# A change to a kernel

A Trainium2 kernel in raw Bass. Each change is traced through the code before it is run; then its result is given, and at the end why.

## The inputs

From the reference program:

~~~python
D_MODEL = 2048
BATCH = 1
SEQ = 256
DEPTH = 1
DEC_BATCH = 8
DEC_SEQ = 4
PAST_LEN = 1024
PAGE_SIZE = 128
D_MIX = D_MODEL
D_SSD = D_MIX // 2
SSD_HEAD_DIM = 64
SSD_HEADS = D_SSD // SSD_HEAD_DIM
SSD_GROUPS = 2
SSD_STATE = 128
SSD_CONV = 4
SSD_CHUNK = 128
CONV_DIM = D_SSD + 2 * SSD_GROUPS * SSD_STATE
D_ATT = D_MIX - D_SSD
ATT_HEAD_DIM = 128
ATT_HEADS = D_ATT // ATT_HEAD_DIM
Q_BLOCK = 128
SB_BIAS_INIT = -7.0
D_FF = 5632
FFN_CONV = 3
IN_DIM = D_SSD + CONV_DIM + SSD_HEADS + 3 * D_ATT
EPS = 1e-6
kernel_name = 'hybrid_ssd_stickbreak_convffn_step'
~~~

The reference program's inputs, by name, type and shape:

~~~text
x_prompt: float32 [1, 256, 2048]
x_sample: float32 [8, 4, 2048]
c_prompt: float32 [1, 2048]
c_sample: float32 [8, 2048]
cache_k: float32 [1, 80, 128, 8, 128]
cache_v: float32 [1, 80, 128, 8, 128]
page_table: int32 [8, 8]
state_ssm: float32 [1, 8, 16, 64, 128]
state_conv: float32 [1, 8, 3, 1536]
state_ffn_conv: float32 [1, 8, 2, 11264]
w_ada: float32 [1, 2048, 12288]
b_ada: float32 [1, 12288]
g_pre_mix: float32 [1, 2048]
g_post_mix: float32 [1, 2048]
g_pre_ffn: float32 [1, 2048]
g_post_ffn: float32 [1, 2048]
w_in: float32 [1, 2048, 5648]
conv_w: float32 [1, 4, 1536]
conv_b: float32 [1, 1536]
dt_bias: float32 [1, 16]
a_log: float32 [1, 16]
d_skip: float32 [1, 16]
g_ssd_norm: float32 [1, 1024]
sb_bias: float32 [1, 8]
w_out: float32 [1, 2048, 2048]
w_ffn_in: float32 [1, 2048, 11264]
ffn_conv_w: float32 [1, 3, 11264]
ffn_conv_b: float32 [1, 11264]
w_ffn_out: float32 [1, 5632, 2048]
~~~

## The kernel

This version passes the check below. Parts that the changes do not touch are left out, as marked.

~~~python
from contextlib import ExitStack
import concourse.bass as bass
from concourse import mybir
F32 = mybir.dt.float32
F32R = mybir.dt.float32r
I32 = mybir.dt.int32
ALU = mybir.AluOpType
ACT = mybir.ActivationFunctionType
ds = bass.ds
P = 128
SSD_CHUNK = 128
KCONV = 4
# ... lines 13 to 43 left out
class Ring:
    def __init__(self, kinds, turns, depths):
# ... lines 46 to 48 left out
        for u, kind in enumerate(kinds):
# ... lines 50 to 58 left out
def hybrid_step(nc, x_prompt, x_sample, c_prompt, c_sample, cache_k, cache_v, page_table, state_ssm, state_conv,
# ... lines 60 to 64 left out
    NB, LS, _ = x_sample.shape
    TS = NB * LS
    T = SEQ + TS
    NT = SEQ // P
    KC = DM // P
    _, _, HS, PD, NS = state_ssm.shape
    DSSD = HS * PD
    SC = DSSD // P
    CD = conv_w.shape[2]
    XC = CD // P
    G = (CD - DSSD) // (2 * NS)
# ... lines 76 to 87 left out
    COL_DT = DSSD + CD
# ... lines 89 to 114 left out
    with ctx:
        BASE = -(-nc.sbuf_base // 32) * 32
        at = lambda name, shape, off, dt=F32: nc.alloc_sbuf_tensor_at(name, shape, dt, offset=BASE + off)
        CH = T * 4
        UNIT = QC * GC * 4
        WREG = RING * UNIT
# ... lines 121 to 140 left out
        later = keep("later", [P, P])
        cmask = keep("cmask", [P, 3 * P])
        sel = keep("sel", [HS, SC, P])
        zbias = keep("zbias", [P, NPG, HA, LS])
        cs = keep("cs", [P, KC * NSEQ + 32])
        small = keep("small", [P, 4 + HA + SC + NSEQ])
        dtb, nega, dskip, eps = (small[0:n, i:i + 1] for i, n in enumerate((HS, HS, HS, P)))
        sbb, dskE = small[:, 4:4 + HA], small[:, 4 + HA:4 + HA + SC]
        fourth = small[:, 4 + HA + SC:]
        incl_s = keep("incl_s", [TS, TS])
        later_s = keep("later_s", [TS, TS])
        before_s = keep("before_s", [TS, TS])
        seq_of = keep("seq_of", [TS, NB])
        gainT = keep("gainT", [P, KC, NSEQ])
        rT = keep("rT", [P, T])
        ptab = keep("ptab", [1, NB * NPG], I32)
        dA_tok = keep("dA_tok", [P, NT + 1, HS])
        dt_tok = keep("dt_tok", [P, NT + 1, HS])
        dend_tok = keep("dend_tok", [P, NT + 2, HS])
        D = cur[0]
        room = nc.sbuf_usable_end - BASE - D
        assert room >= 99840 + CH, room
        rawx, wlox = at("rawx", [P, QC, GC], D + 91648), at("wlox", [P, QC, GC], D + 91648, F32R)
        whi_in = [at(f"whi_in{j}", [P, QC, GC], off, F32R)
                  for j, off in enumerate((D + 18432, D + 26624, DEPTHS[1] * UNIT))]
        hhi = at("hhi", [P, 2, QC, T], D, F32R)
        hlo = at("hlo", [P, 2, QC, T], D + 8 * CH, F32R)
        sq0 = at("sq0", [P, KC, T], D)
        proj = at("proj", [P, PC, T], D + 32 * CH)
        xrow = at("xrow", [P, NT + 1, DM], D + 32 * CH)
        vrow = at("vrow", [P, 6, P], D + 61440)
        crow = at("crow", [NSEQ, DM], D + 64512)
        frow = at("frow", [P, 11, P], D + 72704)
        srow = at("srow", [P, 3, P], D + 78336)
        hf = at("hf", [P, QC, T], D + 91648)
        wdt = at("wdt", [P, KC, HS], D + 87552)
        arow = at("arow", [P, GC], D + 89600)
        dtraw = at("dtraw", [HS, T], D + 99840)
        pages = at("pages", [P, PLACES, HA, DH], D)
        kstage = at("kstage", [P, NT + 1, DATT], 0)
        vtok = at("vtok", [P, NT + 1, DATT], D + 87552)
        kt_a, kt_b = (at(n, [P, 2, HA, P], off) for n, off in (("kt_a", WREG), ("kt_b", 22528)))
        oT = at("oT", [P, AC, T], WREG + 8192)
        pz = [at(f"pz{k}", [P, 3 * P], D + 78336 + 1536 * k) for k in range(2)]
        pa = [at(f"pa{k}", [P, 3 * P], D + 84480 + 1536 * k) for k in range(2)]
        psp = [at(f"psp{k}", [P, 3 * P], D + 33792 + 1536 * k) for k in range(2)]
        pw = [at(f"pw{k}", [P, 3 * P], D + 81408 + 1536 * k) for k in range(2)]
        o_new = at("o_new", [P, HA, TS], WREG + 25088)
        dz, da, dsp = (at(n, [P, NPG, HA, LS], WREG + 26624 + 1024 * i) for i, n in enumerate(("dz", "da", "dsp")))
        dw = at("dw", [P, 2, NPG, HA, LS], WREG + 18432)
        ccol = at("ccol", [P, 3, 27, 4], WREG + 26624)
        cout = at("cout", [27 * 4, 3, P], WREG + 26624 + 1536)
        zrow = at("zrow", [P, 2, P], WREG + 17408)
        later_pages = at("later_pages", [P, NPG, HA, LS], WREG + 21504)
        qmask = at("qmask", [P, HA * (HQ + LS)], WREG + 22528)
        orow = at("orow", [P, 2, P], D + 32768)
        sp_new = at("sp_new", [TS, HA, TS], WREG + 30848)
        xc = at("xc", [P, XC, T], D)
        xraw = at("xraw", [P, XC, T], 0)
        ctmp = at("ctmp", [P, XC, TS], 13824)
        dtT, dA_T, t1, t2, t3 = (at(n, [HS, T], 15360 + CH * i) for i, n in enumerate(("dtT", "dA_T", "t1", "t2", "t3")))
        xdt_tok = at("xdt_tok", [P, NT + 1, DSSD], D + 87552)
        xde_s = at("xde_s", [TS, DSSD], D + 26112)
        B_tok = at("B_tok", [P, NT + 1, G, NS], D + 33792)
        yoff_s = at("yoff_s", [P, SC, TS], D + 32256)
        xde = at("xde", [P, 3, DSSD], D + 46080)
        yT = at("yT", [P, SC, T], D + 59904)
        ohi = at("ohi", [P, AC, T], D + 69120, F32R)
        olo = at("olo", [P, AC, T], D + 78336, F32R)
        h0 = at("h0", [P, 3, SC, NS], D + 13824)
        h0T = [at(f"h0T{k}", [P, DSSD], off) for k, off in enumerate((D + 91648, D + 87552))]
        c_own = at("c_own", [P, NB, G, TS], WREG + 13312)
        ysrow = at("ysrow", [G * TS, DSSD // G], D + 55296)
        steps = [at(f"steps{k}", [P, 2, NT, P], WREG + 2048 * k) for k in range(2)]
        steps_s = at("steps_s", [TS, HS, TS], WREG + 4096)
        sco_s = at("sco_s", [TS, HS, TS], WREG + 24576)
        hnew = at("hnew", [P, 2, SC, NS], WREG)
        eaE = at("eaE", [P, SC, P + TS], WREG + 8192)
        cbm = at("cbm", [P, G, T], WREG + 28800)
        dec, sco = ([at(f"{n}{k}", [P, 2, NT, P], off) for k, off in enumerate(o)]
                    for n, o in (("dec", (D + 22016, D + 24064)), ("sco", (WREG + 20224, WREG + 22528))))
        h1T = at("h1T", [P, DSSD], D + 46080)
        acT = at("acT", [HS, T], WREG + 31104)
        bm_s = [at(f"bm_s{k}", [TS, G, NS], D + 30208 + 1024 * k) for k in range(2)]
        ytmp = at("ytmp", [P, SC, P], WREG + 15616)
        rg = at("rg", [P, G, T], D + 55296)
        sq1 = at("sq1", [P, SC, T], D + 46080)
        yhi = at("yhi", [P, SC, T], D, F32R)
        ylo = at("ylo", [P, SC, T], D + SC * CH, F32R)
        mT = at("mT", [P, KC, T], D + 16 * CH)
        sq2 = at("sq2", [P, KC, T], D + 32 * CH)
        h2f = at("h2f", [P, KC, T], D + 48 * CH)
        h2hi = at("h2hi", [P, KC, T], D, F32R)
        h2lo = at("h2lo", [P, KC, T], D + 16 * CH, F32R)
        fT = at("fT", [P, KC, T], D + 32 * CH)
        UP = SEQ + KFFN - 1 + NB * (LS + KFFN - 1)
        ghi = at("ghi", [P, MC, T], D + 55296, F32R)
        glo = at("glo", [P, MC, T], D + 59904, F32R)
        fw = at("fw", [P, 4, 2, MC], D + 64512)
        ug = at("ug", [P, MC, UP], D + 73728)
        uv = at("uv", [P, MC, UP], D + 78624)
        cg = at("cg", [P, MC, UP], D + 83520)
        cv = at("cv", [P, MC, UP], D + 88416)
        pcol = at("pcol", [P, 2 * FC, 2], D + 93312)
        gt = at("gt", [P, MC, T], D + 94016)
        x2tok = at("x2tok", [P, NT + 1, DM], D)
        fcomp = at("fcomp", [P, 11, P], D + 24576)
        FREE = ring.slot[len(ring.slot) - RING - 1]
        fstage = at("fstage", [P, 11, P], FREE * UNIT)
        ghi2 = at("ghi2", [P, MC, T], D + 65856, F32R)
        glo2 = at("glo2", [P, MC, T], D + 30208, F32R)
        fpstage = at("fpstage", [2 * FC, 2, P], D + 35840)
        fsq = at("fsq", [P, 2, T], D + 98624)
        fsum = at("fsum", [P, T], D + 64640)
        rtok = at("rtok", [P, NT + 2], D + 65792)
        gtok = at("gtok", [P, NT + 1, DM - GC], D + 73728)
        gf = at("gf", [P, 4, T], D + 94016)
        ps = ctx.enter_context(nc.psum_tensor("ps", [P, 8, 512], F32))
        def sem(name):
            return ctx.enter_context(nc.semaphore(name))
        raw_full = [sem(f"raw_full{j}") for j in range(DEPTHS[0])]
        hi_ready, lo_ready, w_used = sem("hi_ready"), sem("lo_ready"), sem("w_used")
        pair_full, pair_act, pair_dve = sem("pair_full"), sem("pair_act"), sem("pair_dve")
        ada_row, fold_full, mod_ready = sem("ada_row"), sem("fold_full"), sem("mod_ready")
        in_c, in_vec, in_ctx, in_x, in_misc = (sem(n) for n in ("in_c", "in_vec", "in_ctx", "in_x", "in_misc"))
        consts = sem("consts")
        pool_c, act_c, dve_c = sem("pool_c"), sem("act_c"), sem("dve_c")
        rows_T = sem("rows_T")
        rows_out, ctx_out = sem("rows_out"), sem("ctx_out")
        x_T, x_out = sem("x_T"), sem("x_out")
        c_ready = sem("c_ready")
        sq_ready, sum_ready, root_ready = sem("sq_ready"), sem("sum_ready"), sem("root_ready")
        xr_ready, hp_ready, hs_ready = sem("xr_ready"), sem("hp_ready"), sem("hs_ready")
        h_hi, h_lo = sem("h_hi"), sem("h_lo")
        dt_full, dt_out = sem("dt_full"), sem("dt_out")
        tok_full, ktok_out, vtok_out, tok_dma = sem("tok_full"), sem("ktok_out"), sem("vtok_out"), sem("tok_dma")
        ccol_ready, ccol_T, ccol_out, ccol_dma = sem("ccol_ready"), sem("ccol_T"), sem("ccol_out"), sem("ccol_dma")
        z_full, z_e, z_sp, tail_full, w_e, w_ready, o_full, o_out = (
            sem(n) for n in ("z_full", "z_e", "z_sp", "tail_full", "w_e", "w_ready", "o_full", "o_out"))
        z_na = sem("z_na")
# ... lines 281 to 292 left out
        h0_full = [sem(f"h0_full{j}") for j in range(3)]
        h0T_full, h0T_out, bm_ready, hn_full, hn_out, ys_full = (
            sem(n) for n in ("h0T_full", "h0T_out", "bm_ready", "hn_full", "hn_out", "ys_full"))
# ... lines 296 to 305 left out
        (dt_na, dt_act, dA_full, dA_ready, ac_full, ac_out, ac_exp, eaE_made,
         acE_full, xdt_full, xdt_out, B_full, bh_out, cbm_made, xde_made, yo_full, yo_out,
         z_silu, y_gated, ysq_ready, y_normed, f_add) = (
            sem(n) for n in ("dt_na", "dt_act", "dA_full", "dA_ready", "ac_full", "ac_out",
                             "ac_exp", "eaE_made", "acE_full", "xdt_full", "xdt_out", "B_full",
                             "bh_out", "cbm_made", "xde_made", "yo_full", "yo_out",
# ... lines 312 to 366 left out
            return wlo[:, ring.slot[u]]
        def high_of(g):
            return whi_in[g % HIGH][:] if g < QUARTERS * PROJ_GROUPS else whi[:, (2 * g + 1) % HIGH]
        def keys_of(n):
            return (kt_a, kt_b)[n % 4 // 2][:, n % 2]
        def smp(ap):
            return ap[:, :, SEQ:T].rearrange("p n (b t) -> p n b t", b=NB)
        def up_units(r, s):
            return BEFORE_FFN + RING * (2 * r + s + max(r - 1, 0))
        def down_units(r):
            return up_units(r + 1, 1) + RING if r + 1 < FC // MC else up_units(r, 1) + 2 * RING
        ADDED = 4 * (FC // MC - 1)
        PARTS = (slice(0, 2), slice(2, 4), slice(4, 8), slice(8, 12), slice(12, 16))
        block = ctx.enter_context(nc.Block())
        @block.sync
        def _(sp):
            pos = Place()
            def load(src):
                u = pos.u
                if ring.free[u]:
                    sp.wait_ge(w_used, ring.free[u])
                sp.dma_start(landed_at(u), src).then_inc(raw_full[ring.slot[u]], 16)
                pos.u += 1
            def rows(w, j, col):
                return w[j * QC * P:(j + 1) * QC * P, ds(col, GC)].rearrange("(q p) n -> p q n", p=P)
            def ada():
                group, j = divmod(pos.ada, RING)
                load(rows(w_ada_v, j, ADA_ORDER[group] * GC))
                pos.ada += 1
            for i in range(FIRST):
                ada()
            for kind in MIXER:
                if kind == "a":
                    ada()
                else:
                    q, g = product_of(pos.g)
                    load(rows(w_in_v, q, g * GC if g < ZX_GROUPS else COL_Q + (g - ZX_GROUPS) * GC))
                    pos.g += 1
            sp.wait_ge(w_used, BEFORE_OUT)
            sp.wait_ge(in_misc, 16 * 6)
            for i, (kind, n) in enumerate(PAGE_ORDER):
                place = PAGE_PLACE[i]
                if place in PAGE_PLACE[:i]:
                    old, last = PAGE_ORDER[max(j for j in range(i) if PAGE_PLACE[j] == place)]
                    if old == "k":
                        sp.wait_ge(kT_full, 2 * (last + 1))
                    else:
                        sp.wait_ge(page_summed, last + 1)
                pg = sp.value_load(ptab[0:1, n:n + 1], min_val=0, max_val=NPOOL - 1)
                cache = cache_k if kind == "k" else cache_v
                sp.dma_start(pages[:, place], cache[0][ds(pg, 1)].rearrange("o k h d -> (o k) h d"))\
                    .then_inc(page_full[place], 16)
            sp.wait_ge(page_summed, NPAGES - 2)
            sp.wait_ge(tok_dma, 16 * 6)
            def mixing(kinds):
                for kind in kinds:
                    if kind == "a":
                        ada()
                    else:
                        q, g = product_of(pos.g)
                        load(rows(w_out_v, q, g * GC))
                        pos.g += 1
            for b in range(NB):
                if b == 2:
                    sp.wait_ge(silu_done, 1)
                    sp.wait_ge(dA_full, 1)
                    mixing(OUTPUT[:EARLY])
# ... lines 434 to 439 stand in the diff
            for half in range(2):
                sp.wait_ge(hn_dma[half], 16 * (NB // 2))
            mixing(OUTPUT[EARLY:])
            def fo(r):
                for n in range(RING):
                    load(w_fo_v[r * GC:(r + 1) * GC, n * GC:(n + 1) * GC].rearrange("(q p) n -> p q n", p=P))
            def round_(r, out):
                for s in range(2):
                    for j in range(RING):
                        load(rows(w_fi_v, j, r * GC + s * DFF))
                if out:
                    fo(r - 1)
            for r in range(FC // MC):
                round_(r, r > 0)
            fo(FC // MC - 1)
            for n in range(2 * NT + 2):
                t, late = divmod(n, 2)
                cols = slice(DM - GC, DM) if late else slice(0, DM - GC)
                sp.wait_ge(y_ready, n + 1)
                if t < NT:
                    sp.dma_start(y_prompt[0, t * P:(t + 1) * P, cols], x2tok[:, t, cols]).then_inc(y_dma, 16)
                else:
                    sp.dma_start(y_sample.rearrange("b t d -> (b t) d")[:, cols], x2tok[0:TS, t, cols]).then_inc(y_dma, 16)
            sp.wait_ge(y_dma, 16 * (2 * NT + 2))
        @block.gpsimd
        def _(pool):
            c = Count(pool, pool_c)
            ge, fill = ALU.is_ge, 0.0
            pool.memset(cs[:], 0.0).then_inc(consts, 1)
            for m, v in ((ident, 0.0), (fourth, 0.0), (ones, 1.0), (incl, 1.0), (later, 1.0), (cmask, 1.0), (sel, 1.0), (incl_s, 1.0),
                         (later_s, 1.0), (before_s, 1.0), (seq_of, 1.0)):
                c.mark(pool.memset(m[:], v))
            c.settle()
            def keep_where(m, pattern, base, cm):
                c.mark(pool.affine_select(out=m, in_=m, compare_op=ge, fill=fill, base=base, pattern=pattern,
                                          channel_multiplier=cm))
            c.mark(pool.affine_select(out=ident[:], in_=ident[:], compare_op=ALU.not_equal, fill=1.0, base=0,
                                      pattern=[[-1, P]], channel_multiplier=1))
            def place(first):
                c.mark(pool.affine_select(out=fourth[:], in_=fourth[:], compare_op=ALU.not_equal, fill=1.0, base=-first,
                                          pattern=[[-1, NSEQ]], channel_multiplier=1))
            place(0)
            keep_where(incl[:], [[1, P]], 0, -1)
            keep_where(later[:], [[-1, P]], -1, 1)
            keep_where(cmask[:, 0:P], [[1, P]], -1, -1)
            keep_where(cmask[:, 2 * P:3 * P], [[1, P]], -1, -1)
            keep_where(sel[:], [[P, SC], [1, P]], 0, -PD)
            keep_where(incl_s[:], [[1, TS]], 0, -1)
            keep_where(later_s[:], [[-1, TS]], -1, 1)
            keep_where(before_s[:], [[1, TS]], -1, -1)
            keep_where(seq_of[:], [[-LS, NB]], 0, 1)
            c.settle()
            keep_where(sel[:], [[-P, SC], [-1, P]], PD - 1, PD)
            place(32)
            keep_where(incl_s[:], [[-LS, NB], [0, LS]], 0, 1)
            keep_where(later_s[:], [[-LS, NB], [0, LS]], 0, 1)
            keep_where(before_s[:], [[-LS, NB], [0, LS]], 0, 1)
            keep_where(seq_of[:], [[LS, NB]], LS - 1, -1)
            c.settle()
            place(64)
            keep_where(incl_s[:], [[LS, NB], [0, LS]], LS - 1, -1)
            keep_where(later_s[:], [[LS, NB], [0, LS]], LS - 1, -1)
            keep_where(before_s[:], [[LS, NB], [0, LS]], LS - 1, -1)
            c.settle()
            place(96)
            c.settle()
            c.link(pool.memset(eps[:], EPS))
# ... lines 507 to 544 left out
            pool.wait_ge(yo_out, 2)
            pool.dma_start(ssm_prompt[0, 0].rearrange("(c a) d n -> (a d) c n", a=P // PD), hnew[:, 1]).then_inc(ssm_dma, 16)
            for b in range(NB):
                pool.wait_ge(hn_out, b + 1)
                pool.dma_start(ssm_sample[0, b].rearrange("(c a) d n -> (a d) c n", a=P // PD), hnew[:, b % 2])\
# ... lines 550 to 588 left out
        def _(pe):
# ... lines 590 to 670 left out
            def sums(sq, chunks, bank):
                for n, k in enumerate(chunks):
# ... lines 673 to 773 left out
            def tail(k):
                pe.wait_ge(z_sp, k + 1)
                o, sp = ps[:, 6], psp[k % 2]
# ... lines 777 to 779 left out
                else:
                    mm(o[:, 0:3 * P], later[:], sp[:], start=True, stop=True)
                    i = mm(o[:, P:2 * P], ones[:], sp[:, 2 * P:3 * P], start=False, stop=True, skip_group_check=True)
# ... lines 783 to 942 left out
                if n == NPAGES + 8:
                    b_rows()
            pe.wait_ge(xdt_out, 3)
            pe.wait_ge(cbm_made, 1)
            def first_state():
                pe.wait_ge(bh_out, 1)
                pe.wait_ge(xde_made, 1)
                for g in range(G):
                    i = mm(ps[:, 6 + g, :], B_tok[:, 0, g, :], xde[:, 0, g * GCH * P:(g + 1) * GCH * P], start=True, stop=True)
                i.then_inc(yo_full, 1)
            def decays_of(bank, chunks):
                pe.wait_ge(bh_out, 2)
                for c in chunks:
                    i = mm(ps[:, bank, (c % 3) * (P + TS):(c % 3 + 1) * (P + TS)], sel[:, c, :], acT[:, P:T], start=True, stop=True)
                i.then_inc(acE_full, 1)
            def decay_sums(c):
                pe.wait_ge(steps_ready, c + 1 + (c >= 2))
                if c >= 2:
                    pe.wait_ge(dec_ready, c - 1 + (c >= 4))
                mm(ps[:, 4 * (c % 2), :], later[:], steps[c % 2][:].rearrange("p a t i -> p (a t i)"),
                   start=True, stop=True).then_inc(seg_full, 1)
            def sample_sums():
                pe.wait_ge(steps_ready, 3)
                mm(ps[0:TS, 1, :], later_s[:], steps_s[:].rearrange("p h i -> p (h i)"), start=True, stop=True)\
                    .then_inc(seg_full, 1)
            def y_diag(c):
                pe.wait_ge(sco_ready, c + 1 + (c >= 4))
                if c >= 2:
                    pe.wait_ge(yd_out, c - 1)
                for t in range(NT):
                    for a in range(2):
                        h = 2 * c + a
                        i = mm(ps[a * PD:(a + 1) * PD, 2 + c % 2, t * P:(t + 1) * P], xdt_tok[:, t, h * PD:(h + 1) * PD],
                               sco[c % 2][:, a, t, :], start=True, stop=True)
                i.then_inc(yd_full, 1)
            def y_samples():
                pe.wait_ge(sco_ready, 5)
                for c in range(SC):
                    for a in range(2):
                        h = 2 * c + a
                        i = mm(ps[a * PD:(a + 1) * PD, 1, c * TS:(c + 1) * TS], xdt_tok[0:TS, NT, h * PD:(h + 1) * PD],
                               sco_s[:, h, :], start=True, stop=True)
                i.then_inc(yd_full, 1)
            decay_sums(0)
            decay_sums(1)
            sample_sums()
            first_state()
            for c in range(SC):
                if c + 2 < SC:
                    decay_sums(c + 2)
                y_diag(c)
                if c == 1:
                    decays_of(6, range(0, 3))
                    decays_of(7, range(3, 6))
                if c == 3:
                    pe.wait_ge(eaE_made, 1)
                    decays_of(6, range(6, SC))
            y_samples()
            pe.wait_ge(eaE_made, 3)
            for c in range(SC):
                i = mm(ps[:, 4 + c // 4, (c % 4) * P:(c % 4 + 1) * P], h1T[:, c * P:(c + 1) * P],
                       xc[:, SC + G + c // GCH, P:2 * P], start=True, stop=True)
            i.then_inc(yo_full, 1)
            for c in range(SC):
                o = ps[:, 6 + c // 4, (c % 4) * P:(c % 4 + 1) * P]
                mm(o, xde[:, 1, c * P:(c + 1) * P], B_tok[:, 0, c // GCH, :], start=True, stop=False)
# ... lines 1009 to 1015 stand in the diff
                    pe.wait_ge(h0T_out, b)
# ... lines 1017 to 1033 stand in the diff
                           start=(b == 0), stop=(b == NB - 1), skip_group_check=True)
                i.then_inc(ys_full, 1)
            pe.wait_ge(ysrow_out, 1)
            for c in range(SC):
                g = c // GCH
                i = mm(ps[:, g, (c % GCH) * TS:(c % GCH + 1) * TS], ysrow[g * TS:(g + 1) * TS, (c % GCH) * P:(c % GCH + 1) * P],
                       ident[g * TS:(g + 1) * TS, g * TS:(g + 1) * TS], start=True, stop=True)
            i.then_inc(ys_T_full, 1)
            pe.wait_ge(hn_out, NB)
            pe.wait_ge(ov_lo, 2)
            for kind in OUTPUT:
                if kind == "a":
                    if pos.ada == FIRST + MIXER.count("a"):
                        pe.wait_ge(root_ready, 1 + G)
                    ada()
                else:
                    n = pos.g - QUARTERS * PROJ_GROUPS
                    if n == 2 * OUT_GROUPS:
                        pe.wait_ge(y_lo, 1)
                    product(lambda k: (yhi[:, k, :], ylo[:, k, :]) if k < SC else (ohi[:, k - SC, :], olo[:, k - SC, :]))
                    if n == 0:
                        pe.wait_ge(ysq_ready, 1)
                        for g in range(G):
                            sums(sq1, range(g * GCH, (g + 1) * GCH), 6 + g)
            fold()
            pe.wait_ge(pair_dve, ALL_DVE)
            norm_sums(sq2)
            norm_sums(sq2)
            def by_rows(bank0, xs, first, last):
                u, g = pos.u, pos.g
                low, high = low_of(u), high_of(g)
                pe.wait_ge(lo_ready, g + 1)
                for q in range(QC):
                    if q % 2 == 0:
                        pe.wait_ge(h_lo, 4 + q // 2 + 1)
                    xh, xl = xs(q)
                    for m in range(MC):
                        o, cols = ps[:, bank0 + m, 0:T], slice(m * P, (m + 1) * P)
                        mm(o, high[:, q, cols], xh, start=(q == 0), stop=False)
                        mm(o, high[:, q, cols], xl, start=False, stop=False)
                        i = mm(o, low[:, q, cols], xh, start=False, stop=False)
                i.then_inc(w_used, 1)
                pos.u += 1
                pos.g += 1
            def up(r, s):
                out0 = r if isinstance(r, int) else 2
                if out0 >= 2:
                    pe.wait_ge(f_add, 4 * r - 5 + s)
                elif r == 1:
                    pe.wait_ge(f_u, s + 1)
                for j in range(RING):
                    if r + s == 0 and j:
                        pe.wait_ge(h_lo, 4 + j + 2)
                    (by_rows if r + s + j == 0 else unit3)(4 * s, lambda q: (h2hi[:, j * QC + q, :], h2lo[:, j * QC + q, :]), j == 0, j == RING - 1)
            def down(r, last=False):
                pe.wait_ge(f_lo, r + 1)
                for n in range(4):
                    if n < 2:
                        if last:
                            pe.wait_ge(f_add, 4 * r - 1 + n)
                        else:
                            pe.wait_ge(f_u, 2 * r + 3 + n)
                    else:
                        pe.wait_ge(f_add, 4 * r + n - 1)
                    unit3(4 * (n % 2), lambda q: (ghi[:, q, :], glo[:, q, :]), True, True)
            ROUNDS = FC // MC
            up(0, 0)
# ... lines 1101 to 1171 left out
        def _(act):
# ... lines 1173 to 1201 left out
            def modulate(f, hi_, shift, part):
                n, p = modulated[0] + 1, part.start // QC
                act.wait_ge(xr_ready, n)
                for j, k in enumerate(range(part.start, part.stop)):
# ... lines 1206 to 1319 left out
            for n in range(LAST_SLOT):
# ... lines 1321 to 1351 left out
                if n == NPAGES + 8:
                    act.wait_ge(B_full, 2)
                    fn(B_tok[:, 0:2], ps[:, 6, :].rearrange("p (t g n) -> p t g n", t=2, g=G), ACT.Copy)
                    fn(B_tok[0:TS, 2], ps[0:TS, 7, 0:G * NS].rearrange("p (g n) -> p g n", g=G), ACT.Copy).then_inc(bh_out, 1)
# ... lines 1356 to 1363 left out
            for k in range(SC):
# ... lines 1365 to 1368 left out
                if k == 1:
                    act.wait_ge(seg_full, 3)
                    fn(sco_s[:].rearrange("p h i -> p (h i)"), ps[0:TS, 1, :], ACT.Exp).then_inc(dec_ready, 1)
                    act.wait_ge(yo_full, 1)
# ... lines 1373 to 1380 left out
            for b in range(NB):
                act.wait_ge(h0T_full, b + 1)
                if b >= 2:
                    act.wait_ge(ys_full, b - 1)
                fn(h0T[b % 2][:].rearrange("p (b x) -> p b x", b=2), ps[:, 0:2, :], ACT.Copy).then_inc(h0T_out, 1)
                if b in (1, 3):
                    act.wait_ge(yo_out, 1)
# ... lines 1388 to 1430 left out
            for p, chunks in enumerate(PARTS):
# ... lines 1432 to 1517 left out
        def _(dve):
            pos = Place()
            c = Count(dve, dve_c)
            tt, ts, stt, cp = dve.tensor_tensor, dve.tensor_scalar, dve.scalar_tensor_tensor, dve.tensor_copy
            MUL, ADD, SUB, MIN, MAX = ALU.mult, ALU.add, ALU.subtract, ALU.min, ALU.max
            dve.wait_ge(consts, 3)
            def vectors():
                dve.wait_ge(rows_T, 2)
                cp(vecT[:, 0, :], ps[:, 2, 0:P])
                cp(vecT[:, 1, 0:V_GS + SC], ps[:, 2, P:P + V_GS + SC]).then_inc(rows_out, 1)
            def contexts():
# ... lines 1529 to 1531 left out
                cp(rows[:, 8:11], ps[:, 1, 0:3 * P].rearrange("p (c r g) -> p c r g", c=3, g=8))
                for g in range(4):
                    cp(xpad[:, 3 * g:3 * g + 3, :, 0:KCONV - 1],
                       ps[:, 3, 0:288].rearrange("p (c b k g) -> p g c b k", c=3, b=NB, g=4)[:, g])
                cp(vecT[:, 2:6, 0:2 * FC], ps[:, 4, :].rearrange("p (v k) -> p v k", v=4)[:, :, 0:2 * FC]).then_inc(rows_out, 1)
# ... lines 1537 to 1542 left out
            def rows_of():
                pos.ada += 1
                dve.wait_ge(w_used, ring.ada[RING * pos.ada - 1] + 1)
                cp(arow[:], ps[:, 7, :]).then_inc(ada_row, 1)
# ... lines 1547 to 1582 left out
            def prepare(f, src, scale, shift, g, lo_, hi_, before):
# ... lines 1584 to 1594 left out
                for p, part in enumerate(PARTS):
# ... lines 1596 to 1616 left out
            def dt_part():
                dve.wait_ge(dt_full, dts[0] + 1)
                if dts[0] == 0:
                    cp(dtraw[:], ps[0:HS, 6, 0:T]).then_inc(dt_out, 1)
# ... lines 1621 to 1626 left out
            cp(xT[:, :, SEQ:T], ps[:, 0, :].rearrange("p (k w) -> p k w", k=KC)).then_inc(rows_out, 1)
            for g in range(4):
                dve.wait_ge(x_T, 6 + g)
                cp(xT[:, 4 * g:4 * g + 4, P:2 * P], ps[:, (5 + g) % 8, :].rearrange("p (m w) -> p m w", m=4)).then_inc(rows_out, 1)
            dve.wait_ge(sum_ready, 1)
            cp(rT[:], ps[:, 5, 0:T]).then_inc(rows_out, 1)
# ... lines 1633 to 1653 left out
            def conv_rows():
                dve.wait_ge(in_misc, 16 * 6)
                cp(zbias[:], sbb[:].unsqueeze(1).unsqueeze(3).to_broadcast([P, NPG, HA, LS]))
                dve.wait_ge(pair_dve, BY_DVE)
                dve.wait_ge(w_used, ring.gemm[QUARTERS * PROJ_GROUPS - 1] + 1)
                for g in range(4):
                    chunks = slice(XP + 3 * g, XP + 3 * g + 3)
                    cp(ccol[:, :, 0:3, g], proj[:, chunks, SEQ - 3:SEQ])
                    i = cp(ccol[:, :, 3:27, g].rearrange("p c (b k) -> p c b k", b=NB), smp(proj)[:, chunks, :, LS - 3:LS])
                i.then_inc(ccol_ready, 1)
                c.mark(cp(xpad[:, :, :, KCONV - 1:], smp(proj)[:, XP:XP + XC]))
# ... lines 1665 to 1681 left out
            for t in range(NT + 1):
# ... lines 1683 to 1685 left out
                cp(vtok[0:w, t, :].rearrange("p (b x) -> p b x", b=2), ps[0:w, 2 * (n % 4):2 * (n % 4) + 2, :])\
# ... lines 1687 to 1693 left out
            def z_of(k):
# ... lines 1695 to 1699 left out
                if k == 0:
                    c.link(ts(z, ps[0:TS, 6, 0:HT], SCALE, None, MUL))
                    c.link(tt(h_t(z), h_t(z), sbb[0:TS].unsqueeze(2).to_broadcast([TS, HA, TS]), ADD))
                else:
                    c.link(ts(z, ps[:, 6, 0:3 * P], SCALE, sbb[:, h:h + 1], MUL, ADD))
                stt(a, z, -1.0, z, MUL, MIN).then_inc(z_na, 1)
            def softplus(k):
                z, sp = extent(pz[k % 2], k), extent(psp[k % 2], k)
                dve.wait_ge(z_e, k + 1)
                c.link(stt(sp, z, 0.0, extent(pa[k % 2], k), MAX, ADD))
                c.link(tt(z, z, sp, SUB))
                if k == 0:
                    tt(sp_new[:], h_t(sp), mask_s, MUL).then_inc(z_sp, 1)
                else:
                    tt(edges(sp), edges(sp), edges(cmask[:]), MUL).then_inc(z_sp, 1)
# ... lines 1715 to 1725 left out
            def k_half(n):
# ... lines 1727 to 1729 left out
                cp(keys_of(n)[:, 4:8, :], ps[:, keys_bank(n, 1), :].rearrange("p (h x) -> p h x", h=4)).then_inc(kT_dve, 1)
# ... lines 1731 to 1733 left out
            def dt_raw():
                c.link(ts(t1[:], dtraw[:], dtb[:], None, ADD))
                stt(t2[:], t1[:], -1.0, t1[:], MUL, MIN).then_inc(dt_na, 1)
            def dt_soft(part):
                if part == 0:
                    dve.wait_ge(dt_act, 1)
                    c.link(ts(nega[:], nega[:], -1.0, None, MUL))
                    dve.wait_ge(dt_act, 3)
                    c.link(ts(t3[:], t2[:], 1.0, None, ADD))
                    c.link(ts(t3[:], t3[:], 1.0, None, SUB))
                    c.link(ts(dA_T[:], t3[:], 0.0, None, ALU.is_equal))
# ... lines 1745 to 1753 left out
                ts(dA_T[:], dtT[:], nega[:], None, MUL).then_inc(dt_na, 1)
            def conv_prompt_part(xs):
                for x in xs:
                    i = ts(xraw[:, x, 0:SEQ], proj[:, XP + x, 0:SEQ], cw(KCONV - 1, x), vecT[:, 1, V_CB + x:V_CB + x + 1], MUL, ADD)
# ... lines 1758 to 1784 left out
            def softplus_pages(b):
# ... lines 1786 to 1788 left out
                for d, src, dst in ((1, dsp, later_pages), (2, later_pages, da)):
                    c.mark(tt(dst[:, 0:NPG - d], src[:, 0:NPG - d], src[:, d:], ADD))
                    c.link(cp(dst[:, NPG - d:], src[:, NPG - d:]))
                tt(later_pages[:, 0:4], da[:, 0:4], da[:, 4:], ADD).then_inc(dn_suffix, 1)
                cp(later_pages[:, 4:], da[:, 4:]).then_inc(dn_suffix, 1)
# ... lines 1794 to 1835 left out
            dve.memset(ps[:, 4, 0:2 * P], 0.0)
            for n in range(LAST_SLOT):
                if n < NPAGES and not keys_by_act(n):
                    k_half(n)
                if n % NPG == 6 and 22 <= n:
                    summed((n - 22) // NPG)
                if head_at(n, 5) is not None:
                    masked(head_at(n, 5))
                if head_at(n, 2) is not None:
                    softplus(head_at(n, 2))
                if n == 9:
                    dve.wait_ge(ccol_dma, 32)
                if n % NPG == 1 and 9 <= n < NPAGES + 9:
                    scored((n - 9) // NPG)
                if n % NPG == 2 and 10 <= n < NPAGES + 10:
                    softplus_pages((n - 10) // NPG)
                if n % NPG == 4 and 12 <= n < NPAGES + 12:
                    log_weights((n - 12) // NPG)
                mixer_part(n)
                if n == 4:
                    dt_raw()
                if n in (8, 11, 13):
                    dt_soft((8, 11, 13).index(n))
                if head_at(n, 0) is not None:
                    z_of(head_at(n, 0))
                if head_at(n, 3) is not None:
                    logs_of(head_at(n, 3))
                if n == NPAGES + 3:
                    dve.wait_ge(ac_full, 1)
                    c.mark(cp(dskE[:], ps[:, 6, 0:SC]))
                if n == NPAGES + 3:
                    dve.wait_ge(dA_full, 1)
                    for rows, at_ in ((dA_tok, 0), (dt_tok, P)):
                        cp(rows[:, 0:NT, :].rearrange("p t h -> p (t h)"), ps[:, 2, at_:at_ + NT * HS])
                        i = cp(rows[0:TS, NT, :], ps[0:TS, 2, at_ + NT * HS:at_ + (NT + 1) * HS])
                    i.then_inc(dA_ready, 1)
                if n == NPAGES + 5:
                    dve.wait_ge(ac_full, 2)
                    cp(acT[:], ps[0:HS, 2, 192:192 + T]).then_inc(ac_out, 1)
                if n == NPAGES + 6:
                    state_inputs()
            dve.wait_ge(ov_hi, 2)
            tt(olo[:, :, SEQ:T], oT[:, :, SEQ:T], ohi[:, :, SEQ:T].bitcast(F32), SUB).then_inc(ov_lo, 1)
            tt(heads(xde_s[:]), heads(xdt_tok[0:TS, NT]), dend_tok[0:TS, 3, :].unsqueeze(2).to_broadcast([TS, HS, PD]), MUL)\
                .then_inc(xde_made, 1)
            def weigh(k):
                dve.wait_ge(dec_ready, k + 1 + (k >= 2))
                if k >= 2:
                    dve.wait_ge(yd_full, k - 1)
                pair = lambda a: a.rearrange("p a t i -> p a (t i)")
                tt(pair(sco[k % 2][:]), pair(dec[k % 2][:]), cbm[:, k // GCH, 0:SEQ].unsqueeze(1).to_broadcast([P, 2, SEQ]), MUL)\
                    .then_inc(sco_ready, 1)
            def weigh_samples():
                dve.wait_ge(dec_ready, 3)
                groups = sco_s[:].rearrange("p (g h) i -> p g h i", g=G)
                tt(groups, groups, cbm[0:TS, :, SEQ:T].unsqueeze(2).to_broadcast([TS, G, HS // G, TS]), MUL).then_inc(sco_ready, 1)
            def diag_out(k):
                dve.wait_ge(yd_full, k + 1)
                stt(yT[:, k, 0:SEQ], xc[:, k, 0:SEQ], dskE[:, k:k + 1], ps[:, 2 + k % 2, 0:SEQ], MUL, ADD).then_inc(yd_out, 1)
            dve.wait_ge(cbm_made, 1)
            for k in range(SC):
                weigh(k)
                if k + 2 < SC:
                    steps_of(k + 2)
                if k:
                    diag_out(k - 1)
                if k == 3:
# ... lines 1903 to 1909 stand in the diff
            dve.wait_ge(yd_out, SC + 1)
            dve.wait_ge(yo_full, 2)
# ... lines 1912 to 1929 stand in the diff
                if b == 1:
                    dve.wait_ge(ssm_dma, 16)
                if b >= 2:
                    dve.wait_ge(hn_dma[b % 2], 16 * (b // 2))
                for k in range(SC):
                    last_token = P + b * LS + LS - 1
                    i = stt(hnew[:, b % 2, k, :], h0[:, b % 3, k, :], eaE[:, k, last_token:last_token + 1],
                            ps[:, 2 + 4 * (b % 2) + k // 4, (k % 4) * P:(k % 4 + 1) * P], MUL, ADD)
                i.then_inc(hn_out, 1)
                if b in (2, 4):
                    lo()
            dve.wait_ge(ys_T_full, 1)
            c.link(tt(yoff_s[:].rearrange("p (g c) x -> p g c x", g=G), eaE[:, :, P:P + TS].rearrange("p (g c) x -> p g c x", g=G), ps[:, 0:G, 0:GCH * TS].rearrange("p g (c x) -> p g c x", c=GCH), MUL))
            c.link(tt(yT[:, :, SEQ:T], yT[:, :, SEQ:T], yoff_s[:], ADD))
            dve.wait_ge(z_silu, 1)
            tt(yT[:], yT[:], proj[:, ZP:ZP + SC, :], MUL).then_inc(y_gated, 1)
            dve.wait_ge(y_gated, 1)
            for g in range(G):
                i = normed(yT[:, g * GCH:(g + 1) * GCH], yT[:, g * GCH:(g + 1) * GCH], rg[:, g], GCH)
            i.then_inc(y_normed, 1)
            def branch_samples(p):
                part = slice(4 * p, 4 * p + 4)
                dve.wait_ge(g1_ready, 1)
                dve.wait_ge(sq_ready, 4 + p + 1)
                c.mark(tt(smp(mT)[:, part], smp(mT)[:, part], per_seq(gainT)[:, part], MUL))
            def sums_of_rows(n):
                dve.wait_ge(sum_ready, n)
                cp(rT[:], ps[:, 5, 0:T]).then_inc(rows_out, 1)
            def low_y():
                dve.wait_ge(y_normed, 1)
                dve.wait_ge(y_hi, 1)
                for k in range(SC):
                    i = stt(ylo[:, k, :], yT[:, k, :], vecT[:, 1, V_GS + k:V_GS + k + 1], yhi[:, k, :].bitcast(F32), MUL, SUB)
                i.then_inc(y_lo, 1)
            n, a = QUARTERS * PROJ_GROUPS, FIRST + MIXER.count("a")
            for kind in OUTPUT:
                if kind == "a":
                    ada(a)
                    a += 1
                else:
                    q, g = product_of(n)
                    if n == QUARTERS * PROJ_GROUPS + 2 * OUT_GROUPS:
                        gain(G1, V_POST_MIX, 0.0).then_inc(g1_ready, 1)
                    if q != 2:
                        for i in range(2):
                            from_psum(mT[:, MC * g + 2 * i:MC * g + 2 * i + 2, :], n, i)
                    if pos.g < QUARTERS * (PROJ_GROUPS + OUT_GROUPS):
                        lo()
                    if q == 1 and g:
                        branch_samples(g - 1)
                    if n == QUARTERS * PROJ_GROUPS + 1:
                        low_y()
                    n += 1
            mod_of()
            dve.wait_ge(mod_ready, 24)
            branch_samples(3)
            sums_of_rows(5)
            norms[0] += 1
            dve.wait_ge(root_ready, norms[0])
            c.link(dve.reciprocal(rT[:], rT[:]))
            dve.wait_ge(m_gained, 4)
            for p in range(4):
                part = slice(4 * p, 4 * p + 4)
                c.link(tt(mT[:, part], mT[:, part], rT[:].unsqueeze(1).to_broadcast([P, 4, T]), MUL))
                tt(xT[:, part], xT[:, part], mT[:, part], ADD).then_inc(x2_ready, 1)
            dve.wait_ge(x2_ready, 4)
            prepare(h2f, xT, SC2, SH2, V_PRE_FFN, h2lo, h2hi, 4)
            dve.wait_ge(g2, 1)
            def taps_of(r):
                cols = vecT[:, 2:6, 0:2 * FC].rearrange("p v (s k) -> p v s k", s=2)[:, :, :, ds(r * MC, MC)]
                c.link(cp(fw[:], cols))
            def conv(r, s):
# ... lines 2002 to 2005 left out
                for k in range(MC):
                    i = ts(o[:, k, 0:W], u[:, k, 2:UP], fw[:, 3, s, k:k + 1], fw[:, 0, s, k:k + 1], MUL, ADD)
# ... lines 2008 to 2074 left out
            def total(k):
                dve.wait_ge(sq_ready, 12 + k + 1)
                if k == 0:
                    cp(fsum[:], fsq[:, 0, :]).then_inc(tile_summed, 1)
# ... lines 2079 to 2081 left out
            def rows_of_gf(g):
                dve.wait_ge(gf_T, 4 * g + 4)
                cp(gtok[:, 0, g * GC:(g + 1) * GC], ps[:, 5, :]).then_inc(gf_out, 1)
                cp(gtok[0:TS, 2, g * GC:(g + 1) * GC], ps[0:TS, 7, :]).then_inc(gf_out, 1)
# ... lines 2086 to 2113 left out
def kernel(**inputs):
# ... lines 2115 to 2124 left out
    for i, shape in enumerate(_OUTS):
# ... lines 2126 to 2129 left out
~~~

## The check

Each version is built for the chip and then run in the instruction-level simulator with its race detector on. The run must end, and the outputs must be finite and agree with the reference within bounds. A version can fail by a data race, a semaphore race, a deadlock, NaN or inf, wrong values, a read of memory that it has not written, or a refusal by the build. The simulator fills memory that was never written with NaN and refuses most reads of bytes that still belong to an earlier tile.

## Change 1, to the kernel above

~~~diff
--- before.py
+++ after.py
@@ -434,6 +434,7 @@
                 if b == 2:
                     sp.wait_ge(yd_full, SC + 1)
                 if b >= 3:
+                    sp.wait_ge(h0T_full, b - 2)
                     sp.wait_ge(hn_out, b - 2)
                 sp.dma_start(h0[:, b % 3], state_ssm[0, b].rearrange("(c a) d n -> (a d) c n", a=P // PD))\
                     .then_inc(h0_full[b % 3], 16)
@@ -1009,7 +1010,6 @@
                 i = mm(o, xde[:, 2, c * P:(c + 1) * P], B_tok[:, 1, c // GCH, :], start=False, stop=True)
             i.then_inc(yo_full, 1)
             pe.wait_ge(yd_out, SC + 1)
-            pe.wait_ge(yo_out, 2)
             def state_T(b):
                 pe.wait_ge(h0_full[b % 3], 16 * (b // 3 + 1))
                 if b:
@@ -1017,17 +1017,24 @@
                 for c in range(SC):
                     i = tr(ps[:, c // 4, (c % 4) * P:(c % 4 + 1) * P], h0[:, b % 3, c, :], P)
                 i.then_inc(h0T_full, 1)
-            state_T(0)
-            for b in range(NB):
-                pe.wait_ge(bm_ready, b + 2)
+            def new_state(b):
+                pe.wait_ge(bm_ready, b + 1 + (b >= 2))
+                if b == 1:
+                    pe.wait_ge(yo_out, 2)
                 if b >= 2:
                     pe.wait_ge(hn_out, b - 1)
                 for c in range(SC):
                     i = mm(ps[:, 2 + 4 * (b % 2) + c // 4, (c % 4) * P:(c % 4 + 1) * P], xde_s[:, c * P:(c + 1) * P],
                            bm_s[b % 2][:, c // GCH, :], start=True, stop=True)
                 i.then_inc(hn_full, 1)
+            new_state(0)
+            for b in range(NB):
+                if b == 0:
+                    pe.wait_ge(yo_out, 1)
+                state_T(b)
                 if b + 1 < NB:
-                    state_T(b + 1)
+                    new_state(b + 1)
+                pe.wait_ge(bm_ready, 3)
                 pe.wait_ge(h0T_out, b + 1)
                 for g in range(G):
                     i = mm(ps[32 * g:32 * g + TS, 4 + g, :], c_own[:, b, g, :], h0T[b % 2][:, g * GCH * P:(g + 1) * GCH * P],
@@ -1903,7 +1910,12 @@
                     weigh_samples()
                 if k == 4:
                     c.mark(tt(yT[:, :, SEQ:T], xc[:, 0:SC, SEQ:T], dskE[:].unsqueeze(2).to_broadcast([P, SC, TS]), MUL))
+            def mask_b(b):
+                ts(bm_s[b % 2][:].rearrange("p g n -> p (g n)"), B_tok[0:TS, NT].rearrange("p g n -> p (g n)"),
+                   seq_of[:, b:b + 1], None, MUL).then_inc(bm_ready, 1)
             diag_out(SC - 1)
+            mask_b(0)
+            mask_b(1)
             dve.wait_ge(yd_full, SC + 1)
             c.settle()
             tt(yT[:, :, SEQ:T], yT[:, :, SEQ:T], ps[:, 1, 0:SC * TS].rearrange("p (c x) -> p c x", c=SC), ADD).then_inc(yd_out, 1)
@@ -1912,18 +1924,14 @@
             dve.wait_ge(eaE_made, 3)
             c.link(tt(ytmp[:], eaE[:, :, 0:P], ps[:, 4:6, :].rearrange("p b (c x) -> p (b c) x", c=4), MUL))
             tt(yT[:, :, P:2 * P], yT[:, :, P:2 * P], ytmp[:], ADD).then_inc(yo_out, 1)
-            dve.wait_ge(yo_full, 3)
-            cp(hnew[:, 1].rearrange("p (b c) n -> p b (c n)", b=2), ps[:, 6:8, :]).then_inc(yo_out, 1)
             c.link(dve.memset(c_own[:], 0.0))
             for b in range(NB):
                 i = cp(c_own[:, b, :, b * LS:(b + 1) * LS], xc[:, SC + G:SC + 2 * G, SEQ + b * LS:SEQ + (b + 1) * LS])
             i.then_inc(bm_ready, 1)
-            def mask_b(b):
-                ts(bm_s[b % 2][:].rearrange("p g n -> p (g n)"), B_tok[0:TS, NT].rearrange("p g n -> p (g n)"),
-                   seq_of[:, b:b + 1], None, MUL).then_inc(bm_ready, 1)
-            mask_b(0)
-            mask_b(1)
+            dve.wait_ge(yo_full, 3)
+            cp(hnew[:, 1].rearrange("p (b c) n -> p b (c n)", b=2), ps[:, 6:8, :]).then_inc(yo_out, 1)
             for b in range(NB):
+                dve.wait_ge(h0_full[b % 3], 16 * (b // 3 + 1))
                 dve.wait_ge(hn_full, b + 1)
                 if b + 2 < NB:
                     mask_b(b + 2)
~~~

### Trace

1. Hunks in order.
 - SP, b >= 3: `sp.wait_ge(h0T_full, b - 2)` joins the `hn_out` wait before the `h0` slot b % 3 is refilled.
 - PE: `pe.wait_ge(yo_out, 2)` leaves the head of the state block.
 - PE: `new_state(b)` (banks 2,3 or 6,7; `xde_s`, `bm_s`) now runs one trip ahead, with state_T(b) inside the loop (banks 0,1). Its `bm_ready` thresholds change, and a `bm_ready` 3 wait stands before the c_own matmuls (banks 4,5).
 - DVE: `mask_b(0)` and `mask_b(1)` move to right after `diag_out(SC - 1)`.
 - DVE: `c_own` is built before `yo_full` 3 and the `hnew[:, 1]` copy. The loop gains an `h0_full` wait.

2. Sizes: SC = 8, G = 2, NB = 8, TS = 32, T = 288, HS = 16, CH = 1152.

3. Does `bm_ready` still name the right producer? DVE increments: mask 0 gives 1, mask 1 gives 2, `c_own` gives 3, then mask 2..7 in the loop give 4..9. `b + 1 + (b >= 2)` gives 1, 2, 4, 5, ..., and 9 for b = 7. Each equals its mask's count. `pe.wait_ge(bm_ready, 3)` covers `c_own`. All increments shown come from DVE, in its strict FIFO, so no count can be met by another increment.

4. Are the inputs of the early masks ready? `B_tok[0:TS, 2]` is written by ACT with `.then_inc(bh_out, 1)`. PE waits `bh_out` 1 in first_state and 2 in decays_of at c == 1, then issues y_diag up to c = 7. `diag_out(7)` waits `yd_full` 8, which follows those waits; the Trainium skill's TensorE page has matmuls complete in program order. `seq_of` comes from the constants. The read is ordered.

5. Are the `bm_s` bytes free that early? They span D+30208 to D+32256. Neighbours: `xde_s` D+26112 to D+30208, `yoff_s` from D+32256, `dec` D+22016 to D+26112, `h0` D+13824 to D+26112, `xc` ends at D+13824, `B_tok` starts at D+33792. `pages` may cover the range; its PE readers precede y_diag in PE order, and `xde_s`, written still earlier, lies over the same kind of page bytes. No printed tile is live there.

6. Does new_state(0) write banks 2,3 too early? Their last readers are `diag_out(6)` and `diag_out(7)`. PE still waits `yd_out` 9, issued after both. `xde_s` was written by DVE before the weigh loop, so `bm_ready` 1 and `yd_out` 9 both follow it.

7. new_state(1) writes banks 6,7, holding the prompt state until the `hnew[:, 1]` copy. Inside it stands `if b == 1: pe.wait_ge(yo_out, 2)`, and that count is the copy's increment. new_state(2) waits `hn_out` 1 for banks 2,3; new_state(7) waits `hn_out` 6, which is trip 5's read of banks 6,7. All ordered.

8. state_T(0) writes banks 0,1. Bank 1 was last read by the `ps[:, 1, 0:SC * TS]` addition, which raises `yd_out` to 9. Bank 0 held decay_sums(6), read by ACT before dec_ready for k = 6, which weigh(6) awaited before y_diag(6). Later trips wait `h0T_out` b. The c_own matmuls write banks 4,5; DVE's `ytmp` read of them ends before `yo_out` 1, awaited at b == 0. The accumulation group in banks 4,5 is not touched by another start=True, since new_state and state_T use banks 2,3,6,7 and 0,1.

9. Is ACT's h0T write now early? `h0T` 0 and 1 lie at D+91648 and D+87552, inside `xdt_tok` (D+87552 to D+99840). ACT waits `h0T_full` 1, after y_diag and y_samples in PE order; `xde_s` was read out of it before that. PE has also issued the matmuls that consume `xde` 1 and 2, so their makers are finished with `xdt_tok`. Slot reuse still waits `ys_full` b - 1.

10. `h0` slots: hn_full(b) may now precede state_T(b), so DVE can no longer infer that h0 has landed. The added wait `16 * (b // 3 + 1)` covers it: b = 0 gives 16, b = 3 gives 32, b = 7 gives 48 on slot 1. Refill for b = 3 waits `h0T_full` 1 and `hn_out` 1; for b = 7, 5 and 5, meaning trip 4, the last user of slot 1. Both readers are covered, and their waits on the slot's semaphore pass before its next DMA. One DMA per semaphore is in flight, as the DMA page asks.

11. `c_own` spans WREG+13312 to WREG+15360. `eaE` ends at WREG+13312 and `ytmp` starts at WREG+15616. `oT` (WREG+8192 to WREG+17408) was consumed before `eaE` was written over it. The memset is linked before the copies, and moving it across `yo_full` 3 passes only PE work on `xde` and `B_tok`.

12. `hnew[:, 1]`: copy gives `yo_out` 2, Pool stores it, and DVE's b = 1 waits `ssm_dma` 16. Trip 0 writes only `hnew[:, 0]`. `yo_out` counts keep their meanings, 1 for `yT` and 2 for the copy.

13. Is there a cycle? PE: state 0 needs `bm_ready` 1 (no later PE work). T(0) needs `yo_out` 1, which needs `yo_full` 2, already issued. State 1 needs `yo_out` 2, which needs `yo_full` 3, already issued. c_own matmuls need `bm_ready` 3, placed before the DVE loop. Trip b = 1: state 2 needs `bm_ready` 4 and `hn_out` 1; DVE trip 0 needs h0 slot 0 and `hn_full` 1, both available. Trip b = 2: T(2) needs the third load, released by `yd_full` 9; state 3 needs `hn_out` 2, whose `ssm_dma` 16 follows `yo_out` 2. Trip b = 3: T(3) needs the load freed by T(0) and `hn_out` 1. Trip 6: state 7 needs `bm_ready` 9, given in DVE trip 5 after `hn_full` 6, and `hn_out` 6. Trip 7 adds no new_state. ACT's `yo_out` 1 wait is met early. The `lo()` calls at b = 2 and 4 keep their place; their bodies are left out, and the loads feeding them are issued before SP's third h0 load as before.

14. Weighing. The riskiest new access is DVE reading `h0[:, b % 3]` ahead of the transposes, with SP refilling behind; the new `h0_full` wait and the paired `h0T_full`/`hn_out` waits close it. Next come banks 6,7, closed by `yo_out` 2 inside new_state(1). Counts, bytes, banks and waits agree, so the forecast is a pass; the remaining doubt lies in left-out lines that might use the `bm_s` bytes.

Verdict before the run: it passes the check (chance of passing: 90 in 100).

### Result

The version failed with a data race.

~~~text
RaceCondition: Single-core race (core 0)
WRITE(rawx_77) without proper synchronization with prior op READ(h0T0_138) which is PE instruction #4599, but this WRITE is only synchronized with PE instructions through #4598. The current op is SDMA packets on HWDGE queue of SP (qSPDynamicHW) engines 0,1,2,3,4,5,6,7,8,9,10,11,12,13,14,15 (#261 on engine 0).
Prior Instruction I-8503 :  PE Matmult wait:S[h0T_out]>=7 out=[dt.float32@ps_set+2048:[[4096, 32], [1, 512]]] in=[dt.float32@h0T0_138_set:[[1024, 128], [1, 512]], dt.float32@c_own_140_set+384:[[512, 128], [1, 32]]] start_tensor_calc=False stop_tensor_calc=False tile_size=(128, 32) tile_position=(0, 0) 
Current Instruction I-2373 :  SP DMACopy wait:S[w_used]>=119 out=[dt.float32@rawx_77_set:[[2048, 128], [512, 4], [1, 512]]] in=[dt.float32@in_w_ada_dram_set+18884096:[[12288, 128], [1572864, 4], [1, 512]]] queue=qSPDynamicHW mode=Copy oob_is_err=True cce_op=AluOpType.bypass single_packet=False ant_dge_precooked=True  update:S[raw_full5]+=16
~~~

## Trying a fix

SP's load into `rawx` (D+91648 to D+99840) overwrites `h0T[0]` (D+91648 to D+95744) without waiting for a PE read of it. `h0T_out` 7 and offset 384 = 6 × 64 identify the c_own matmul of trip 6. The `w_used` 119 belongs to the load. Before `mixing(OUTPUT[EARLY:])`, SP waits only for `hn_dma`, hence `hn_out` 8 and `hn_full` 8. Formerly new_state(7) followed the trip 6 c_own matmuls, so this sufficed. The change calls `new_state(b + 1)` before them; `hn_full` 8 reaches only the preceding instruction, #4598. SP needs `ys_full` 7, which trip 6 raises after both groups. Waiting at the loads retains the early state matmuls. Trip 7 reads `h0T[1]`, which ends where `rawx` starts.

~~~diff
--- before.py
+++ after.py
@@ -441,4 +441,5 @@
             for half in range(2):
                 sp.wait_ge(hn_dma[half], 16 * (NB // 2))
+            sp.wait_ge(ys_full, NB - 1)
             mixing(OUTPUT[EARLY:])
             def fo(r):
~~~

`ys_full` 7 completes both last reads of `h0T[0]` before SP writes `rawx`. Increment 8 follows the seven counted ones in PE order, so the wait has no semaphore race. All `h0` loads are issued before it, so PE trip 6 needs nothing SP withholds, and no cycle appears. The remaining risk is another left-out reader or writer that relied on `hn_full` following the preceding trip's c_own matmuls; the printed ones show none. Chance of passing: 88 in 100.

The patched version passed the check.

The run confirms that ordering SP's later loads after trip 6's reads removes the reported race and brings no new failure; the patched version was not run on a chip. The patch cures the fault. Every load of `OUTPUT[EARLY:]` now waits for `ys_full` 7, including those that do not land in `rawx`, so their overlap with that read is given up. That `hn_dma` counts Pool's stores rests on a left-out line.

## Why change 1 failed

The deciding rule is in the Trainium skill's overview page: the engines run independently, and unsynced concurrent access to the same memory is a real hazard. A semaphore orders only what precedes its increment, so a completed state product says nothing of reads that PE issues after it.

Before the change, those reads came first in PE order, and the stores' chain protected them without a wait of its own. A chip has no added ordering here, so the load could overwrite state still being read; how often timing would expose it is not run.

The trace in hindsight. Step 9 stopped short. It gave the address, "`h0T` 0 and 1 lie at D+91648 and D+87552", but compared it only with the previous tenant, `xdt_tok`, and with slot reuse through `ys_full`. It never asked who writes those bytes next, although the printed `rawx` declaration starts at the same D+91648.

Step 10 treated the earlier `hn_full` as a matter for `h0` alone and missed that the same signal also released `rawx`. Following `hn_dma` back and placing `new_state(7)` in the new PE loop would have shown the gap. Step 14's claim that bytes and waits agree therefore fails. The `bm_ready` thresholds of step 3 and the bank orders of steps 6 to 8 hold on recount.

To carry over. When an instruction that raises a semaphore moves ahead of other reads on its engine, follow every later wait that rests on it, including those through another engine and a DMA, and check the next tenant of each buffer those reads use.
